# A change to a kernel

A Trainium2 kernel in raw Bass. Each change is traced through the code before it is run; then its result is given, and at the end why.

## The inputs

From the reference program:

~~~python
D_MODEL = 1024
BATCH = 1
SEQ = 512
DEPTH = 2
GRID_W = 64
CTX_LEN = 256
N_MIXERS = 2
N_CONV_LAYERS = (DEPTH + 1) // 2
N_ATTN_LAYERS = DEPTH // 2
CONV_WIDTH = 31
HEAD_DIM = 64
N_HEADS = D_MODEL // HEAD_DIM
N_KV_HEADS = N_HEADS // 4
GQA_GROUP = N_HEADS // N_KV_HEADS
QKV_DIM = (N_HEADS + 2 * N_KV_HEADS) * HEAD_DIM
WINDOW = 128
BLOCK = 128
ROPE_BASE = 10000.0
D_FF = 2816
FFN_CONV_WIDTH = 3
EPS = 1e-6
NEG = -1e30
DEPTH_2 = 1
MIX_WIDTH = D_MODEL
ATTN_HEADS = 6
ATTN_KV_HEADS = 2
ATTN_GROUP = ATTN_HEADS // ATTN_KV_HEADS
ATTN_WIDTH = ATTN_HEADS * HEAD_DIM
ATTN_KV_WIDTH = ATTN_KV_HEADS * HEAD_DIM
BLOCK_Q = 128
N_BUCKETS = 32
MAX_EXACT = N_BUCKETS // 2
MAX_DISTANCE = WINDOW
RWKV_HEADS = 6
RWKV_HEAD_DIM = 64
RWKV_WIDTH = RWKV_HEADS * RWKV_HEAD_DIM
D_DECAY_LORA = 32
D_AAA_LORA = 32
D_MV_LORA = 16
D_GATE_LORA = 64
RWKV_SHIFT_COLS = 3 * RWKV_WIDTH + D_DECAY_LORA + D_AAA_LORA + D_GATE_LORA
MEM_TOKENS = 256
MEM_HEADS = 4
CONV_WIDTH_2 = 3
def setup_inputs(seed=0):
    out = dict(first_inputs(seed))
    for name, value in second_inputs(seed + 1).items():
        if name != "x":
            out[name + "_2"] = value
    return out
def setup_inputs(seed=0):
    import zlib
    import numpy as np
    out = dict(_drawn_inputs(seed))
    spreads = {}
    factors = {'norm1_g': 3.09,
     'conv_b_pw1': 8.0,
     'conv_b_dw': 4.605,
     'conv_ln_g': 2.749,
     'conv_ln_b': 7.936,
     'conv_b_pw2': 4.519,
     'attn_sink': 64.0,
     'ffn_b_dw': 4.151,
     'attn_q_norm_2': 5.678,
     'attn_k_norm_2': 5.225,
     'attn_sinks_2': 41.488,
     'rwkv_w2_2': 8.394,
     'rwkv_k_k_2': 26.946,
     'rwkv_ln_b_2': 33.91,
     'mem_norm_g_2': 6.989,
     'mem_q_norm_2': 8.0,
     'mem_k_norm_2': 8.0,
     'conv_b_2': 11.91,
     'rel_bias_2': 4.381,
     'rwkv_a2_2': 3.026,
     'rwkv_k_a_2': 4.545,
     'rwkv_ln_w_2': 6.387,
     'ffn_norm_g_2': 2.743}
    for name, (base, spread) in spreads.items():
        noise = np.random.default_rng([zlib.crc32(name.encode()), seed]).standard_normal(out[name].shape)
        drawn = base * np.exp(spread * noise) if base else spread * noise
        out[name] = jnp.asarray(drawn.astype(out[name].dtype))
    for name, factor in factors.items():
        out[name] = (out[name] * factor).astype(out[name].dtype)
    return out
~~~

## The kernel

This version passes the check below. Parts that the changes do not touch are left out, as marked.

~~~python
from contextlib import ExitStack
import concourse.bass as bass
from concourse import mybir
import numpy as np
P = 128
D = 1024
KD = D // P
SEQ = 512
CTX = 256
TOK = SEQ + CTX
DFF = 2816
FT = DFF // P
HALF = FT // 2
# ... lines 14 to 19 stand in the diff
KAPPA = float(np.exp(-0.5))
NEG = -1e30
F32 = mybir.dt.float32
F32R = mybir.dt.float32r
# ... lines 24 to 28 left out
def done(n):
    return n + LEAD
# ... lines 31 to 39 left out
COL, _n = {}, 0
for _name, _rows in PARAM_ROWS:
    COL[_name] = _n
    _n += _rows
N_ROWS = _n
PT = -(-N_ROWS // P)
# ... lines 46 to 54 left out
Q0, ROWS_OF, _q = {}, {}, 0
ROWS_AT = []
for _name, _chunks, _rows in STREAMS:
    Q0[_name], ROWS_OF[_name] = _q, _rows
    ROWS_AT += [_rows] * _chunks
    _q += _chunks
N_CHUNKS = dict((s[0], s[1]) for s in STREAMS)
Q_ALL = _q
ADA_FIRST = 2 * D // 256
NORMS = ["n10", "ln", "n20", "n11", "n21"]
NN = {s: i for i, s in enumerate(NORMS)}
def constants():
    eye = np.eye(P, dtype=np.float32)
    ones = np.ones((P, P), np.float32)
# ... lines 69 to 76 left out
    high = np.zeros((P, P), np.float32)
# ... lines 78 to 83 left out
    row, col = (pos // 64).astype(np.float32), (pos % 64).astype(np.float32)
# ... lines 85 to 87 left out
    before = np.where(k >= q, 0.0, NEG).astype(np.float32)
    after = np.where(k <= q, 0.0, NEG).astype(np.float32)
# ... lines 90 to 99 left out
    second = np.concatenate([low, high, anti, tri, mask] + levels, 1)
# ... lines 101 to 112 left out
class Program:
    def __init__(self, nc, ctx, A):
        self.nc, self.A, self.ctx = nc, A, ctx
        base = -(-nc.sbuf_base // 64) * 64
        self.top = base
        def region(nbytes):
            at = self.top
            self.top += -(-nbytes // 64) * 64
            return at
        def at(name, offset, shape, dt=F32):
            return nc.alloc_sbuf_tensor_at(name, [P] + shape, dt, offset=offset)
        self.h = at("h", region(KD * TOK * 4), [KD, TOK])
        r_x = region(2 * KD * TOK * 4)
        self.x_hi = at("x_hi", r_x, [KD, TOK], F32R)
        self.x_lo = at("x_lo", r_x + KD * TOK * 4, [KD, TOK], F32R)
        r_g = region(2 * HALF * TOK * 4)
        self.r_x, self.r_g = r_x, r_g
# ... lines 130 to 144 stand in the diff
        self.sm_neg = at("sm_neg", region(64), [4])
        self.sm_sum = at("sm_sum", region(64), [4])
        self.sm_sink = at("sm_sink", region(64), [4])
        self.sm_den = at("sm_den", region(64), [4])
        self.sm_rd = at("sm_rd", region(64), [4])
        self.nsinks = at("nsinks", region(24 * 4), [24])
        self.cend = at("cend", region(48 * 4), [4, 3, 4])
        self.gn = at("gn", region(6 * 6 * 4), [6, 6])
        self.fmg = at("fmg", region(32), [KD])
        self.mod_rows_at = region(4 * 256 * 4)
        self.mod_rows = at("mod_rows", self.mod_rows_at, [4 * 256])
# ... lines 156 to 165 left out
        self.mod_t = at("mod_t", r_s + 6 * ln, [2, P])
        self.x_rows = at("x_rows", r_g, [6, D])
        self.p_rows = at("p_rows", r_g + 6 * D * 4, [PT, P])
# ... lines 169 to 182 left out
        self.ada_first = [ada_x[:, i, :, :] for i in range(6)] + [ada_tail[:, i, :, :] for i in range(2)]
        self.ada_ring = [ada_tail[:, i, :, :] for i in range(2)] + [ada_s[:, i, :, :] for i in range(2)]
        self.vp = at("vp", r_g, [KD, self.vw])
        self.cv = at("cv", r_g + KD * self.vw * 4, [KD, TOK])
# ... lines 187 to 221 left out
        self.bias = nxt("bias", [6, 2 * P])
# ... lines 223 to 254 left out
        self.at = at
        self.ps = ctx.enter_context(nc.psum_tensor("ps", [P, 4096], F32))
    def sem(self, name, counting=True):
        return self.ctx.enter_context(self.nc.semaphore(name))
    def pair(self, n, lo=0, hi=TOK):
        return self.ps[:, n * 1024 + lo:n * 1024 + hi]
    def col(self, name, r=0):
        c = COL[name] + r
        return self.prm[:, c:c + 1]
# ... lines 264 to 275 left out
def build(nc, A, out, stop=None):
    with ExitStack() as ctx:
        build_in(nc, ctx, A, out, stop)
def build_in(nc, ctx, A, out, stop):
# ... lines 280 to 285 stand in the diff
    s_ada = [sem(f"s_ada{i}", False) for i in range(ADA_FIRST)]
    s_mod = sem("s_mod", False)
    s_modt = sem("s_modt", False)
    s_ring = [sem(f"s_ring{i}", False) for i in range(4)]
    s_kf = sem("s_kf", False)
    s_mem = sem("s_mem", False)
    s_out = sem("s_out", False)
    hi_ready = sem("hi_ready")
    lo_ready = sem("lo_ready")
    tile_done = sem("tile_done")
    evac = sem("evac")
    ada_used = sem("ada_used")
    start_t = sem("start_t")
    start_c = sem("start_c")
    zero_ready = sem("zero_ready")
    sc_ready = sem("sc_ready")
    mod_rows = sem("mod_rows")
    mod_t = sem("mod_t")
# ... lines 304 to 306 left out
    stat_ready = sem("stat_ready")
# ... lines 308 to 312 left out
    h_ready = sem("h_ready")
    gate_ready = sem("gate_ready")
    v_ready = sem("v_ready")
# ... lines 316 to 321 stand in the diff
    silu_ready = sem("silu_ready")
    prod_ready = sem("prod_ready")
    ghi_ready = sem("ghi_ready")
    g_ready = sem("g_ready")
    f_res = sem("f_res")
    rope_r = sem("rope_r")
    rope_c = sem("rope_c")
    turn_t = sem("turn_t")
    turn_c = sem("turn_c")
    att_s = sem("att_s")
# ... lines 332 to 334 left out
    att_t = sem("att_t")
    att_ea = sem("att_ea")
    att_ed = sem("att_ed")
    att_o = sem("att_o")
# ... lines 339 to 348 left out
    order = ["start", "ada", "n10", "pw1", "ln", "pw2", "n20", "ffn0", "n11", "qkv", "attn", "wo",
             "n21", "ffn1", "final", "mix", "w_in", "mixers", "w_out", "ffn2_norm", "ffn2"]
    if stop:
        order = order[:order.index(stop) + 1]
# ... lines 353 to 357 left out
    q_end = sum(N_CHUNKS[s] for s in used_streams)
# ... lines 359 to 400 left out
    def low_stream(pool, name, first=0, last=None):
        K, q0 = ROWS_OF[name], Q0[name]
        n, full = N_CHUNKS[name], N_CHUNKS[name] // 4
        def one(it, u):
            slot = (q0 + u) % 2
            pool.wait_ge(hi_ready, done(q0 + 4 * it + u + 1))
            pool.tensor_tensor(M.w_lo[:, slot, 0:K * P], M.raw[:, slot, 0:K * P],
                               M.w_hi[:, slot, 0:K * P].bitcast(F32), ALU.subtract).then_inc(lo_ready, 1)
        if last is not None:
            for i in range(first, last):
                one(i // 4, i % 4)
            return
        if full >= 2:
            with pool.Fori(0, full) as it:
                for u in range(4):
                    one(it, u)
        else:
            full = 0
        for i in range(4 * full, n):
            one(i // 4, i % 4)
    def high(act, name, it, u):
        q0 = Q0[name]
        if isinstance(it, int):
            q = q0 + 4 * it + u + 2
            if q >= q_end:
                return
            K = ROWS_AT[q]
        else:
            K = ROWS_OF[name]
        slot = (q0 + u) % 2
        act.wait_ge(s_raw[slot], raw_count(q0, it, u + 2))
        act.wait_ge(tile_done, done(q0 + 4 * it + u + 1))
        act.activation(M.w_hi[:, slot, 0:K * P], M.raw[:, slot, 0:K * P], ACT.Copy).then_inc(hi_ready, 1)
    def high_first(act):
        for q in range(min(2, q_end)):
            act.wait_ge(s_raw[q], 16)
            act.activation(M.w_hi[:, q, 0:ROWS_AT[q] * P], M.raw[:, q, 0:ROWS_AT[q] * P], ACT.Copy)\
                .then_inc(hi_ready, 1)
    LAT, BOTH, MEM = [(0, SEQ)], [(0, SEQ), (SEQ, CTX)], [(SEQ, CTX)]
# ... lines 440 to 446 left out
        slot, pair = (q0 + u) % 2, PW1_PAIR[u] if name == "pw1" else (q0 + u) % 4
# ... lines 448 to 460 left out
    def products(pe, name, it, u, segs, from_g=0):
        chunk_start(pe, name, it, u)
        for n, (t0, tn) in enumerate(segs):
            for k in range(ROWS_OF[name]):
                if from_g and n == 0 and u == 0 and isinstance(it, int) and it == 0:
                    pe.wait_ge(g_ready, done(from_g - HALF + k + 1))
                mm = tile_products(pe, name, u, t0, tn, k)
        mm.then_inc(tile_done, 1)
    LAG = 3
    def first_two(pe, name, segs, norm, between=None):
        for step in range(KD + LAG):
            for u, k in ((0, step), (1, step - LAG)):
# ... lines 473 to 482 left out
                if k == KD - 1:
                    mm.then_inc(tile_done, 1)
                    if u == 0 and between:
                        between()
    def peeled_chunks(eng, n):
        full = (n - 2) // 4
        for u in range(4):
            yield 0, u
        if full >= 3:
            with eng.Fori(1, full) as it:
                for u in range(4):
                    yield it, u
        else:
            full = 1
        for i in range(4 * full, n):
            yield i // 4, i % 4
    def stream_pe(pe, name, segs_of, from_g=0, norm=None, between=None):
        if norm:
            first_two(pe, name, segs_of(0, 0), norm, between)
        for it, u in peeled_chunks(pe, N_CHUNKS[name]) if norm else chunks(pe, N_CHUNKS[name]):
            if norm and isinstance(it, int) and it == 0 and u < 2:
# ... lines 504 to 510 stand in the diff
            if name.endswith("norm_2") and r == 1:
                c = COL[name]
                for half in (0, 1):
                    sp.dma_start(M.p_rows[c % P:c % P + 1, c // P, half * HD:(half + 1) * HD], src)\
                        .then_inc(s_cst, 16)
                continue
            dims = " ".join(f"d{i}" for i in range(len(src.shape)))
            flat = src.rearrange(f"{dims} -> ({dims})") if len(src.shape) > 1 else src
            flat = flat.rearrange("(r c) -> r c", c=P)
            r0 = 0
            while r0 < r:
                c = COL[name] + r0
                n = min(r - r0, P - c % P)
                sp.dma_start(M.p_rows[c % P:c % P + n, c // P, :], flat[r0:r0 + n, :]).then_inc(s_cst, 16)
# ... lines 525 to 534 stand in the diff
    def ada_load(sp, it, n, layer, column):
        sp.wait_ge(ada_used, done(12 * it + (ADA_FIRST + n - 3)))
        sp.dma_start(M.ada_ring[n % 4], ada_src[:, layer, :, bass.ds(column, 256)]).then_inc(s_ring[n % 4], 16)
    def pw1_sp(sp):
        def w(it, u):
            q0 = Q0["pw1"]
            if 4 * it + u >= 2 if isinstance(it, int) else True:
                sp.wait_ge(lo_ready, done(q0 + 4 * it + u - 1))
            c = column("pw1", it, u)
            if not isinstance(c, int):
                c = sp.snap(c)
            sp.dma_start(M.raw[:, (q0 + u) % 2, 0:KD * P].rearrange("p (k c) -> p k c", c=P),
                         w_src["pw1"][:, :, bass.ds(c, P)]).then_inc(s_raw[(q0 + u) % 2], 16)
# ... lines 548 to 552 left out
        sp.wait_ge(ada_used, done(ADA_FIRST))
        first(0)
        first(1)
        sp.wait_ge(x_ready, done(8))
# ... lines 557 to 561 left out
        with sp.Fori(0, 2) as it:
            for u in range(4):
                w(it + 1, u)
                for n in range(3 * u - 3, 3 * u + 3) if u % 2 else ():
                    ada_load(sp, it + 1, n, 1, sp.snap(it * (12 * 256) + n * 256))
        w(3, 0)
        w(3, 1)
        for n in range(4):
# ... lines 570 to 617 stand in the diff
        pe.wait_ge(mod_rows, done(MOD_GROUPS if second else 2))
        pe.wait_ge(s_modt, 32 if not second else 64)
        for s in (0, 1):
# ... lines 621 to 656 stand in the diff
            dve.tensor_tensor(M.mods[:, lo:hi, s], M.pair(3, s * n + lo, s * n + hi),
                              M.prm[:, COL["ada_b"] + lo:COL["ada_b"] + hi], ALU.add)
    def norm_gains(dve, l, w):
        m0 = 48 * l + 8 * (1 + 3 * w)
        for s in (0, 1):
            c = COL[("norm1_g", "norm2_g")[w]] + 8 * l
            dve.scalar_tensor_tensor(out=M.scg[:, l, w, s, :], in0=M.mods[:, m0:m0 + 8, s], scalar=1.0,
# ... lines 664 to 670 stand in the diff
        norm_gains(dve, 0, 0)
        dve.tensor_tensor(M.fmg[:, :], M.prm[:, COL["final_g"]:COL["final_g"] + KD],
                          M.prm[:, COL["mix_norm_g_2"]:COL["mix_norm_g_2"] + KD], ALU.mult)
        dve.drain().then_inc(mod_ready, 1)
    def ada_rest_dve(dve):
        dve.wait_ge(mod_t, done(2))
# ... lines 677 to 691 left out
    NORM_Q = {"n10": 0, "ln": Q0["pw2"], "n20": Q0["up00"], "n11": Q0["qkv"], "n21": Q0["up10"]}
    NORM_H = {"n10": "start", "n20": "pw2", "n11": "down01", "n21": "wo"}
# ... lines 694 to 697 left out
        return [(0, 0, SEQ)] + ([(1, SEQ, TOK)] if w == TOK else [])
    def norm_source(eng, name, k):
        if name == "ln":
# ... lines 701 to 707 stand in the diff
    mem_ready = sem("mem_ready")
    mem_t = sem("mem_t")
    def norm_pair(name):
        return 1 if name == "n10" else (NORM_Q[name] + 2) % 4
    def norm_pe(pe, name):
        i, pair, w = NN[name], norm_pair(name), NORM_W[name]
        pe.wait_ge(evac, done(NORM_Q[name]))
        pe.wait_ge(sq_used, done(7 * i + 7))
        for t0, tn in (BOTH if w == TOK else LAT):
            mm = pe.matmul(M.pair(pair, t0, t0 + tn), ones, M.n_t[:, 0, t0:t0 + tn], start=True, stop=True)
        mm.then_inc(stat_ready, 1)
    EARLY = {"pw2": "n20", "down01": "n11", "wo": "n21"}
    def square_act(act, name, k):
        i, w = NN[name], NORM_W[name]
        src = norm_source(act, name, k)
        if k == 0:
            act.wait_ge(x_ready, done(8 * i))
            if name == "n11":
                act.wait_ge(g_ready, done(HALF * 2))
# ... lines 727 to 730 left out
        dst = M.n_sq[:, k % 2, 0:w] if k else M.n_t[:, 0, 0:w]
        act.activation(dst, src, ACT.Square).then_inc(sq_ready, 1)
    def add_square_dve(dve, name, k):
# ... lines 734 to 739 left out
        dve.tensor_tensor(M.n_t[:, 0, 0:w], M.n_sq[:, k % 2, 0:w], M.n_t[:, 0, 0:w], ALU.add).then_inc(sq_used, 1)
    def early_act(act, stream, m):
        if stream in EARLY and m:
            square_act(act, EARLY[stream], m - 1)
        if stream == "down11":
            if m < KD:
                act.wait_ge(mem_t, done(m + 1))
                act.activation(M.h[:, m, SEQ:TOK], M.pair(m % 4, SEQ, SEQ + CTX), ACT.Copy).then_inc(mem_ready, 1)
# ... lines 748 to 764 left out
            self.high, self.x, self.sq, self.sum = (sem(f"{name}_{x}") for x in ("high", "x", "sq", "sum"))
# ... lines 766 to 770 left out
    mix_stat, mix_t, mix_sd = sem("mix_stat"), sem("mix_t"), sem("mix_sd")
    ffn2_stat, ffn2_sd = sem("ffn2_stat"), sem("ffn2_sd")
    scaled = sem("scaled")
    def parts_act(act, X, k):
        t0, t1 = X.cols
# ... lines 776 to 787 left out
        for n, g in enumerate(X.squares):
            dst = M.n_sq if k else M.n_t
            ins = act.activation(dst[:, n, t0:t1], M.h[:, k, t0:t1], ACT.Square, scale=g(k) if g else 1.0)
        ins.then_inc(X.sq, 1)
    def parts_dve(dve, X, k):
        t0, t1 = X.cols
# ... lines 794 to 801 left out
        for n in range(len(X.squares)):
            ins = dve.tensor_tensor(M.n_t[:, n, t0:t1], M.n_sq[:, n, t0:t1], M.n_t[:, n, t0:t1], ALU.add)
# ... lines 804 to 806 left out
    def mix_stats_pe(pe):
# ... lines 808 to 811 left out
        pe.matmul(odd_bank("w_in", 1, CTX), ones, M.n_t[:, 0, SEQ:TOK], start=True, stop=True).then_inc(mix_stat, 1)
    def mix_stats_act(act):
        act.wait_ge(mix_t, done(1))
        act.activation(M.rt[:, :], M.rt[:, :], ACT.Sqrt, scale=1.0 / D, bias=eps2_col).then_inc(mix_sd, 1)
        act.activation(M.r1[:, :], odd_bank("w_in", 2), ACT.Sqrt, scale=1.0 / D, bias=eps_col)
        act.activation(M.rm[:, :], odd_bank("w_in", 1, CTX), ACT.Sqrt, scale=1.0 / D, bias=eps_col).then_inc(mix_sd, 1)
    def mix_stats_dve(dve):
        dve.wait_ge(mix_stat, done(1))
        dve.tensor_scalar(M.rt[:, :], odd_bank("w_in", 2), EPS, None, ALU.mult)
        dve.drain()
        dve.tensor_tensor(M.rt[:, :], odd_bank("w_in", 3), M.rt[:, :], ALU.add).then_inc(mix_t, 1)
# ... lines 823 to 825 left out
    def ffn2_stats_pe(pe):
        pe.wait_ge(FFN2.sum, done(7))
        pe.matmul(odd_bank("up20", 2), ones, M.n_t[:, 0, 0:SEQ], start=True, stop=True).then_inc(ffn2_stat, 1)
    def ffn2_stats_act(act):
        act.wait_ge(ffn2_stat, done(1))
        act.activation(M.rt[:, :], odd_bank("up20", 2), ACT.Sqrt, scale=1.0 / D, bias=eps_col).then_inc(ffn2_sd, 1)
# ... lines 832 to 835 left out
    def norm_act(act, name):
        i, pair, w = NN[name], norm_pair(name), NORM_W[name]
# ... lines 838 to 840 left out
        act.wait_ge(stat_ready, done(i + 1))
        act.activation(M.n_y[:, 0, 0:w], M.pair(pair, 0, w), ACT.Sqrt, scale=1.0 / D, bias=eps_col)\
            .then_inc(rms_ready, 1)
        if name == "n10":
# ... lines 845 to 850 stand in the diff
            if k >= 2:
                act.wait_ge(x_ready, done(8 * i + k - 1))
            else:
                act.wait_ge(rstd_ready, done(i + 1))
            fn = ACT.Silu if name == "ln" else ACT.Identity
            dst = M.n_y[:, k % 2, :]
            for s, t0, t1 in norm_segs(name):
                scale, shift = scale_of(name, k, s)
                ins = act.activation(dst[:, t0:t1], M.n_t[:, k % 2, t0:t1], fn, scale=scale, bias=shift)
            act.drain()
            act.activation(M.x_hi[:, k, 0:w], M.n_y[:, k % 2, 0:w], ACT.Copy).then_inc(y_ready, 1)
    def norm_dve(dve, name):
        i, pair, w = NN[name], norm_pair(name), NORM_W[name]
# ... lines 864 to 875 left out
        for k in range(KD):
            src = norm_source(dve, name, k)
            dve.tensor_tensor(M.n_t[:, k % 2, 0:w], M.pair(pair, 0, w), src, ALU.mult).then_inc(t_ready, 1)
            if k:
                low(k - 1)
        low(KD - 1)
    def prime(eng, sems):
# ... lines 883 to 889 stand in the diff
                continue
            c = COL[name]
            n += (c + r - 1) // P - c // P + 1
        return n
    rows_out = M.at("rows_out", M.r_g, [4, D])
    out_t = sem("out_t")
    out_c = sem("out_c")
    h_count = {"start": "start", "ada": "start", "n10": "start", "pw1": "start", "ln": "start", "pw2": "pw2",
               "n20": "pw2", "ffn0": "down01", "n11": "down01", "qkv": "down01", "attn": "down01", "wo": "wo",
               "n21": "wo", "ffn1": "down11", "final": "final", "mix": "final", "w_in": "final",
               "mixers": "final", "w_out": "w_out", "ffn2_norm": "w_out", "ffn2": "down21"}
    def finish_pe(pe):
        pe.wait_ge(h_ready, done(H[h_count[order[-1]]]))
        pe.wait_ge(evac, done(q_end))
        pe.wait_ge(x_ready, done(8 * sum(st in NN for st in order)))
        for t in range(SEQ // P):
            for k in range(KD):
                mm = pe.transpose(M.pair(t, k * P, (k + 1) * P), M.h[:, k, t * P:(t + 1) * P], ident)
            mm.then_inc(out_t, 1)
    def finish_dve(dve):
        for t in range(SEQ // P):
            dve.wait_ge(out_t, done(t + 1))
            dve.tensor_copy(M.rows_out_t[:, t, :], M.pair(t, 0, D)).then_inc(out_c, 1)
    def finish_sp(sp):
        for t in range(SEQ // P):
            sp.wait_ge(out_c, done(t + 1))
            sp.dma_start(out[0, t * P:(t + 1) * P, :], M.rows_out_t[:, t, :]).then_inc(s_out, 16)
        sp.wait_ge(s_out, 16 * (SEQ // P))
    M.rows_out_t = rows_out
    eps_col = M.one[:, 0:1]
    eps2_col = M.one[:, 3:4]
# ... lines 921 to 960 stand in the diff
            act.wait_ge(tile_done, done(Q0["pw1"] + i + 1))
            if j >= 2:
                act.wait_ge(v_ready, done(j - 1))
            act.activation(M.gate[:, slot, :], M.pair(pair_g), ACT.Sigmoid,
                           bias=M.col("conv_b_pw1", j + 8)).then_inc(gate_ready, 1)
# ... lines 966 to 968 left out
        copy_conv(act, 7)
    def group_step(g):
        it, c = g // 3, g % 3
# ... lines 972 to 990 stand in the diff
        for k in range(KD):
            dve.scalar_tensor_tensor(out=M.cv[:, k, :], in0=M.pair(pair), scalar=-1.0 / D, in1=M.cv[:, k, :],
                                     op0=ALU.mult, op1=ALU.add).then_inc(cv_cent, 1)
    def pw2_act(act):
        q0 = Q0["pw2"]
        for m in range(8):
            high(act, "pw2", m // 4, m % 4)
            act.wait_ge(tile_done, done(q0 + m + 1))
            for s, (t0, tn) in enumerate(BOTH):
                o = M.pair((q0 + m) % 4, t0, t0 + tn)
                ins = act.activation(o, o, ACT.Identity, scale=M.mods[:, 16 + m, s:s + 1],
                                     bias=M.b2g1[:, s, m:m + 1])
            ins.then_inc(f_res, 1)
            early_act(act, "pw2", m)
        early_act(act, "pw2", 8)
    def pw2_dve(dve):
        q0 = Q0["pw2"]
        for m in range(8):
            dve.wait_ge(f_res, done(m + 1))
            dve.tensor_tensor(M.h[:, m, :], M.pair((q0 + m) % 4), M.h[:, m, :], ALU.add).then_inc(evac, 1)
# ... lines 1011 to 1021 left out
    def up_act(act, b, hf, w):
# ... lines 1023 to 1025 left out
        for it, u in chunks(act, 2 * HALF):
# ... lines 1027 to 1036 left out
            for t, pr, dst in ((0, pa, M.f_a), (1, pb, M.f_b)):
                ins = act.activation(dst[:, slot, 0:w], M.pair(pr, 0, w), ACT.Identity,
# ... lines 1039 to 1045 left out
    def up_dve(dve, b, hf, w):
# ... lines 1047 to 1050 left out
        for it, u in chunks(dve, 2 * HALF):
            if b == 2:
                o = M.pair((q0 + u) % 4, 0, w)
                dve.wait_ge(tile_done, done(q0 + 4 * it + u + 1))
                ins = dve.tensor_tensor(o, o, M.rt[:, :], ALU.mult)
# ... lines 1056 to 1063 left out
            for n, tap in enumerate(t for t in range(3) if SHIFTS[b][t]):
# ... lines 1065 to 1067 left out
                for t, pr, dst in ((0, pa, M.f_a), (1, pb, M.f_b)):
                    for t0, t1 in segs:
                        o0, o1 = (t0 - sh, t1) if sh < 0 else (t0, t1 - sh)
                        ins = dve.scalar_tensor_tensor(
# ... lines 1072 to 1083 left out
        for it, u in chunks(act, N_CHUNKS[name]):
# ... lines 1085 to 1088 left out
    def down_dve(dve, b, hf, w):
        name = f"down{b}{hf}"
        q0 = Q0[name]
        for m in range(8):
            dve.wait_ge(tile_done, done(q0 + m + 1))
            for s, (t0, tn) in enumerate(BOTH if w == TOK else LAT):
                o = M.h[:, m, t0:t0 + tn]
                src = M.pair((q0 + m) % 4, t0, t0 + tn)
# ... lines 1097 to 1140 left out
    def att_pe(pe, X):
# ... lines 1142 to 1149 left out
        def turn(u):
            x = X.units[u]
            pe.wait_ge(att_n, done(X.u0 + u + 1))
            for m, (k0, nk, _) in enumerate(x.parts):
                j = X.piece[u] + m
                if j >= 3:
                    eng, count = X.pieces[j - 3]
# ... lines 1157 to 1188 left out
        for m, (k0, nk, by) in enumerate(x.parts):
# ... lines 1190 to 1378 left out
        before, after = M.fr[:, 2 * P:3 * P], M.fr[:, 3 * P:4 * P]
# ... lines 1380 to 1466 left out
    T_S = Steps("step_t", [f"head{i}" for i in range(6)] + ["rr", "head6", "head7", "kd", "vt", "mv", "bias"]
                + [f"z{n}" for n in N4] + [f"a{c}" for c in C3] + ["kk0", "bonus0"] + [f"g{c}" for c in C3]
                + ["cum0", "cum1", "cum2", "kk1", "bonus1", "kk2", "bonus2"]
                + [x for n in N4 for x in tensor_steps(n)] + ["x03", "u3", "y3", "yt3"])
# ... lines 1471 to 1481 left out
    P_S = Steps("step_p", [f"lv{e}{gr}{n}" for n in N4 for e in range(1, 7) for gr in (0, 1)])
# ... lines 1483 to 1558 left out
        for it, u in peeled_chunks(pe, 17):
# ... lines 1560 to 1627 left out
        for it, u in peeled_chunks(dve, 17):
# ... lines 1629 to 1847 left out
        at = (6 + hh % 2) * 512 + (hh // 2) * HD
        return M.ps[:, at:at + HD]
    def bank(b, n=384, at=0):
# ... lines 1851 to 1987 left out
    def rw_act(act):
        def x0(n):
            T_S.after(act, f"x0{n}")
            for p in (0, 1):
                ins = act.activation(of_parity(M.x0[:, :], p), heads(bank(6 + p, 192)), ACT.Copy)
# ... lines 1993 to 1999 left out
        def turned(n):
            T_S.after(act, f"yt{n}")
            for c in C3:
                ins = act.activation(M.y1[:, c, :], bank(6, P, c * P), ACT.Identity,
# ... lines 2004 to 2028 left out
        for step in (x0, u, deviation, turned, high_part):
            step(3)
    def rw_dve(dve):
# ... lines 2032 to 2058 left out
        def state_and_variance(n):
            T_S.after(dve, f"y{n}")
            if n < 3:
# ... lines 2062 to 2065 left out
                for c in C3:
                    src = M.z[:, c, :] if n else ps_s[:, c, :]
                    ins = dve.tensor_scalar(M.z[:, c, :], src, M.cend[:, 3, c, n:n + 1], None, ALU.mult)
# ... lines 2069 to 2087 left out
        def gated(n):
            S_S.after(dve, f"yt{n}")
            for c in C3:
                b = M.h[:, 2 * c + n // 2, SEQ + (n % 2) * P:SEQ + (n % 2 + 1) * P]
                dve.tensor_tensor(M.y1[:, c, :], M.y1[:, c, :], b, ALU.add)
            dve.drain()
            V_S.mark(dve.tensor_tensor(M.y1[:, :, :], M.y1[:, :, :], M.pj[:, 0:3, n * P:(n + 1) * P], ALU.mult), f"y3{n}")
        def low_part(n):
            S_S.after(dve, f"hi{n}")
# ... lines 2097 to 2103 stand in the diff
            for gr in (0, 1):
                inv_start(n, gr)
            for e in range(1, 7):
# ... lines 2107 to 2110 left out
        for step in (state_and_variance, normed, gated, low_part):
            step(3)
    def w_out_dve(dve):
        q0 = Q0["w_out"]
        for m in range(8):
            dve.wait_ge(tile_done, done(q0 + m + 1))
            o = M.h[:, m, 0:SEQ]
            dve.tensor_tensor(o, M.pair((q0 + m) % 4, 0, SEQ), o, ALU.add).then_inc(evac, 1)
# ... lines 2119 to 2121 left out
    M.n_param_dma = count_param_dmas()
    block = ctx.enter_context(nc.Block())
    @block.sync
    def _(sp):
        prime(sp, [])
        start_sp(sp)
        for name in used_streams:
            if name == "pw1":
                pw1_sp(sp)
            else:
                load_stream(sp, name)
# ... lines 2133 to 2139 stand in the diff
        pool.memset(M.one[:, 2:3], 0.0)
# ... lines 2141 to 2149 stand in the diff
                V_S.after(pool, "abc2")
                pool.memset(M.m4[:, :, :, :], 0.0).then_inc(zero_ready, 1)
# ... lines 2152 to 2168 stand in the diff
            if st == "mix":
                mix_stats_act(act)
            if st == "ffn2_norm":
# ... lines 2172 to 2197 left out
            if st in ("ffn0", "ffn1", "ffn2"):
                b, w = int(st[3]), TOK if st == "ffn0" else SEQ
                for hf in (0, 1):
                    up_act(act, b, hf, w)
# ... lines 2202 to 2208 stand in the diff
                mean_pe(pe)
            if st in NN:
                norm_pe(pe, st)
# ... lines 2212 to 2310 left out
~~~

## The check

Each version is built for the chip and then run in the instruction-level simulator with its race detector on. The run must end, and the outputs must be finite and agree with the reference within bounds. A version can fail by a data race, a semaphore race, a deadlock, NaN or inf, wrong values, a read of memory that it has not written, or a refusal by the build. The simulator fills memory that was never written with NaN and refuses most reads of bytes that still belong to an earlier tile. The race detector takes semaphore waits and drains, with what follows from them, as order. Queue order serves between TensorE's matmuls and transposes, except in the row-tile case below; on another engine it does not order a compute instruction's write after an earlier compute instruction's read, whatever the distance. It also counts as data races, when nothing orders them, two engines on one PSUM bank and 32-partition quadrant, reads included; two matmuls from different row tiles of one tiling mode into one bank and quadrant; and two Pool instructions in which different Q7 cores both read or both write the same 16 partitions, the cores being counted from each operand's start partition. A wait on an engine's compute instruction covers its earlier compute instructions. Most reads of SBUF or PSUM bytes last written under another tensor's name are refused, padding included.

## Change 1, to the kernel above

~~~diff
--- before.py
+++ after.py
@@ -14,6 +14,7 @@
 HD = 64
 TAPS = 31
 PAD = TAPS // 2
+PE_TAPS = 4
 EPS = 1e-6
 GN_EPS = 64e-5
 L2_EPS = 1e-12
@@ -130,15 +131,22 @@
         self.g_hi = at("g_hi", r_g, [HALF, TOK], F32R)
         self.g_lo = at("g_lo", r_g + HALF * TOK * 4, [HALF, TOK], F32R)
         w = HALF * P * 4
-        self.raw = at("raw", region(2 * w), [2, HALF * P])
-        self.w_hi = at("w_hi", region(2 * w), [2, HALF * P], F32R)
-        self.w_lo = at("w_lo", region(2 * w), [2, HALF * P], F32R)
+        r_raw, r_whi = region(2 * w), region(2 * w)
+        self.raw = at("raw", r_raw, [2, HALF * P])
+        self.w_hi = at("w_hi", r_whi, [2, HALF * P], F32R)
+        r_wlo = region(2 * w)
+        self.w_lo = at("w_lo", r_wlo, [2, HALF * P], F32R)
+        self.cv_sum = at("cv_sum", r_wlo, [2, HALF * P])[:, :, KD * P:HALF * P]
+        behind_8 = KD * P * 4
+        self.sc32 = at("sc32", r_whi + behind_8, [KD, 32])
+        diag = [at(f"diag{i}", r_raw + i * w + behind_8, [3, P]) for i in (0, 1)]
+        more = at("diag_more", r_whi + w + behind_8, [3, P])
+        self.diag = [[diag[i][:, n, :] for n in range(3)] + [more[:, i, :]] for i in (0, 1)]
         self.prm = at("prm", region(PT * P * 4), [PT * P])
         self.kb = at("kb", region(3 * P * 4), [3 * P])
         self.mods = at("mods", region(96 * 2 * 4), [96, 2])
         self.scg = at("scg", region(64 * 4), [2, 2, 2, KD])
         self.b2g1 = at("b2g1", region(16 * 4), [2, KD])
-        self.sc = at("sc", region(16 * 4), [2 * KD])
         self.sinks = at("sinks", region(24 * 4), [24])
         self.one = at("one", region(32), [8])
         self.sm_max = at("sm_max", region(64), [4])
@@ -280,6 +288,7 @@
     M = Program(nc, ctx, A)
     sem = M.sem
     ident, ones, head1 = M.kb[:, 0:P], M.kb[:, P:2 * P], M.kb[:, 2 * P:3 * P]
+    s_kb = sem("s_kb", False)
     s_cst = sem("s_cst", False)
     s_rows = sem("s_rows", False)
     s_raw = [sem(f"s_raw{i}", False) for i in range(2)]
@@ -316,6 +325,9 @@
     tap_done = sem("tap_done")
     cv_ready = sem("cv_ready")
     cv_cent = sem("cv_cent")
+    diag_ready = sem("diag_ready")
+    pe_taps = sem("pe_taps")
+    cv_sum = sem("cv_sum")
     mu_ready = sem("mu_ready")
     mid_ready = sem("mid_ready")
     taps_ready = sem("taps_ready")
@@ -504,7 +516,7 @@
                 continue
             products(pe, name, it, u, segs_of(it, u), from_g)
     def start_sp(sp):
-        sp.dma_start(M.kb[:, :], A["k_base"]).then_inc(s_cst, 16)
+        sp.dma_start(M.kb[:, :], A["k_base"]).then_inc(s_kb, 16)
         sp.wait_ge(zero_ready, done(1))
         for name, r in PARAM_ROWS:
             src = A[name]
@@ -525,10 +537,10 @@
                 r0 += n
         sp.dma_start(M.sinks[:, 0:16], A["attn_sink"][0:1, :].to_broadcast([P, 16])).then_inc(s_cst, 16)
         sp.dma_start(M.sinks[:, 16:22], A["attn_sinks_2"][0:1, :].to_broadcast([P, 6])).then_inc(s_cst, 16)
-        sp.dma_start(M.x_rows[:, 0:4, :], A["x"][0].rearrange("(t p) d -> p t d", p=P)).then_inc(s_rows, 16)
-        sp.dma_start(M.x_rows[:, 4:6, :], A["ctx"][0].rearrange("(t p) d -> p t d", p=P)).then_inc(s_rows, 16)
-    cond = M.sc[:, :].rearrange("p (s k) -> p k s", s=2)
     ada_src = A["ada_w"].rearrange("l (kt p) c -> p l kt c", p=P)
+    def rows_load(act):
+        act.dma_start(M.x_rows[:, 0:4, :], A["x"][0].rearrange("(t p) d -> p t d", p=P)).then_inc(s_rows, 16)
+        act.dma_start(M.x_rows[:, 4:6, :], A["ctx"][0].rearrange("(t p) d -> p t d", p=P)).then_inc(s_rows, 16)
     def ada_first_load(act):
         for n in range(ADA_FIRST):
             act.dma_start(M.ada_first[n], ada_src[:, 0, :, n * 256:(n + 1) * 256]).then_inc(s_ada[n], 16)
@@ -570,48 +582,59 @@
             ada_load(sp, 3, n, 0, (ADA_FIRST + 12 + n) * 256)
         for u in (2, 3):
             w(3, u)
+    PRM_BANKS = (6, 7, 4)
     def start_pe(pe):
+        pe.wait_ge(s_kb, 16)
+        pe.wait_ge(s_rows, 32)
+        for k in range(KD):
+            if k >= 3:
+                pe.wait_ge(start_c, done(k - 2))
+            for t in range(6):
+                mm = pe.transpose(M.pair(k % 3, t * P, (t + 1) * P), M.x_rows[:, t, k * P:(k + 1) * P], ident)
+            mm.then_inc(start_t, 1)
         pe.wait_ge(s_cst, 16 * M.n_param_dma)
         for t in range(PT):
-            bank = t // 4
-            mm = pe.transpose(M.ps[:, bank * 512 + (t % 4) * P:bank * 512 + (t % 4 + 1) * P],
-                              M.p_rows[:, t, :], ident)
+            if t == 8:
+                pe.wait_ge(start_c, done(6))
+            at = PRM_BANKS[t // 4] * 512 + t % 4 * P
+            mm = pe.transpose(M.ps[:, at:at + P], M.p_rows[:, t, :], ident)
             if t % 4 == 3 or t == PT - 1:
                 mm.then_inc(start_t, 1)
-        pe.wait_ge(s_rows, 32)
+    def start_act(act):
         for k in range(KD):
-            pair = (k + 2) % 3
-            if k >= 1:
-                pe.wait_ge(start_c, done(k + 1))
-            for t in range(6):
-                mm = pe.transpose(M.pair(pair, t * P, (t + 1) * P), M.x_rows[:, t, k * P:(k + 1) * P], ident)
-            mm.then_inc(start_t, 1)
-    def start_act(act):
-        act.wait_ge(start_t, done(1))
-        act.activation(M.prm[:, 0:512], M.ps[:, 0:512], ACT.Copy).then_inc(start_c, 1)
-        act.wait_ge(start_t, done(2))
-        act.activation(M.prm[:, 512:1024], M.ps[:, 512:1024], ACT.Copy).then_inc(start_c, 1)
-        act.wait_ge(start_t, done(3))
-        act.activation(M.prm[:, 1024:PT * P], M.ps[:, 1024:PT * P], ACT.Copy).then_inc(start_c, 1)
-        act.wait_ge(start_c, done(3))
-        act.activation(M.sc[:, :], M.prm[:, COL["c"]:COL["c"] + 16], ACT.Silu).then_inc(sc_ready, 1)
-        for k in range(KD):
-            act.wait_ge(start_t, done(4 + k))
-            act.activation(M.h[:, k, :], M.pair((k + 2) % 3), ACT.Copy).then_inc(start_c, 1)
+            act.wait_ge(start_t, done(k + 1))
+            act.activation(M.h[:, k, :], M.pair(k % 3), ACT.Copy).then_inc(start_c, 1)
+        for n, bank in enumerate(PRM_BANKS):
+            act.wait_ge(start_t, done(KD + n + 1))
+            w = min(512, PT * P - 512 * n)
+            act.activation(M.prm[:, 512 * n:512 * n + w], M.ps[:, bank * 512:bank * 512 + w], ACT.Copy)\
+                .then_inc(start_c, 1)
+        act.wait_ge(start_c, done(KD + 3))
+        act.wait_ge(zero_ready, done(2))
+        act.activation(M.sc32[:, :, 0:2].rearrange("p k s -> p s k"),
+                       M.prm[:, COL["c"]:COL["c"] + 16].rearrange("p (s k) -> p s k", s=2), ACT.Silu)\
+            .then_inc(sc_ready, 1)
     mod_dram = nc.dram_tensor("mod_scratch", (2, 2 * 6 * D), F32, kind="Internal").ap()
     MOD_GROUPS = 2 + 10
+    def mods_at(g):
+        return (6 + g % 2) * 512 + g // 2 % 2 * 256
     def ada_products(pe, weights, n):
-        c = n // 4
+        g = n // 4
+        if n % 4 == 0 and g >= 2:
+            pe.wait_ge(mod_rows, done(g - 1))
+        at = mods_at(g) + n % 4 // 2 * P
         for k in range(KD):
-            mm = pe.matmul(M.ps[32 * c:32 * c + 2, 3 * 1024 + (n % 4) * 256:3 * 1024 + (n % 4 + 1) * 256],
-                           cond[:, k, :], weights[:, k, :], start=(k == 0), stop=(k == KD - 1),
-                           tile_position=(0, 32 * c))
-        mm.then_inc(ada_used, 1)
+            for q in range(4):
+                mm = pe.matmul(M.ps[32 * q:32 * q + 32, at:at + P], M.sc32[:, k, :],
+                               weights[q // 2][:, k, q % 2 * P:(q % 2 + 1) * P], start=(k == 0), stop=(k == KD - 1),
+                               tile_position=(0, 32 * q))
+        mm.then_inc(ada_used, 2)
     def ada_pe(pe):
         pe.wait_ge(sc_ready, done(1))
-        for n in range(ADA_FIRST):
+        for n in range(0, ADA_FIRST, 2):
             pe.wait_ge(s_ada[n], 16)
-            ada_products(pe, M.ada_first[n], n)
+            pe.wait_ge(s_ada[n + 1], 16)
+            ada_products(pe, M.ada_first[n:n + 2], n)
         turn_mods_pe(pe, 0)
     def turn_mods_pe(pe, second):
         n = 96 if second else 16
@@ -621,36 +644,47 @@
             mm = pe.transpose(M.pair(3, s * n, (s + 1) * n), M.mod_t[0:n, s, :], ident[0:n, 0:n])
         mm.then_inc(mod_t, 1)
     def group_act(act, g, layer, column):
-        c = g if g < 2 else (g - 2) % 3
         act.wait_ge(ada_used, done(4 * g + 4))
-        if g >= 2:
-            act.wait_ge(s_mod, 16 * g)
-        r = slice(32 * c, 32 * c + 2)
-        act.activation(M.mod_rows[r, :], M.ps[r, 3 * 1024:4 * 1024], ACT.Copy).then_inc(mod_rows, 1)
+        if g >= 4:
+            act.wait_ge(s_mod, 64 * (g - 3))
+        rows_ = M.mod_rows[:, g % 4 * 256:(g % 4 + 1) * 256]
+        act.activation(rows_, M.ps[:, mods_at(g):mods_at(g) + 256], ACT.Copy).then_inc(mod_rows, 1)
         act.wait_ge(mod_rows, done(g + 1))
         at = layer * 6 * D + column
-        act.dma_start(mod_dram[:, at:at + 1024], M.mod_rows[r, :]).then_inc(s_mod, 16)
+        dst = mod_dram[:, at:at + 1024].rearrange("s (j q c) -> s q j c", j=2, q=4)
+        for q in range(4):
+            act.dma_start(dst[:, q, :, :], rows_[32 * q:32 * q + 2, :].rearrange("s (j c) -> s j c", j=2))\
+                .then_inc(s_mod, 16)
     def mods_back_act(act, second):
         n = 96 if second else 16
-        act.wait_ge(s_mod, 16 * (MOD_GROUPS if second else 2))
+        act.wait_ge(s_mod, 64 * (MOD_GROUPS if second else 2))
         if second:
             act.wait_ge(v_ready, done(7))
         for s in (0, 1):
             act.dma_start(M.mod_t[0:n, s, :], mod_dram[s:s + 1, 0:n * P].rearrange("o (m p) -> (o m) p", p=P))\
                 .then_inc(s_modt, 16)
+    def taps_pe(pe, j):
+        pe.wait_ge(v_ready, done(j + 1))
+        pe.wait_ge(diag_ready, done(j + 1))
+        for tap in range(PE_TAPS):
+            for t0, t1, at in ((0, SEQ, VLAT), (SEQ, TOK, VCTX)):
+                mm = pe.matmul(M.pair(j % 2, t0, t1), M.diag[j % 2][tap],
+                               M.vp[:, j, at - PAD + tap:at - PAD + tap + t1 - t0], start=(tap == 0),
+                               stop=(tap == PE_TAPS - 1))
+        mm.then_inc(pe_taps, 1)
     def pw1_pe(pe):
         first_two(pe, "pw1", BOTH, "n10")
-        for it, u in peeled_chunks(pe, 16):
-            peeled = isinstance(it, int)
-            if not (peeled and 4 * it + u < 2):
+        for i in range(16):
+            it, u = i // 4, i % 4
+            if i >= 2:
                 products(pe, "pw1", it, u, BOTH)
             if u % 2 == 0:
                 continue
-            for n in range(3 * u - 3, 3 * u + 3) if not peeled or it < 3 else range(4 if u == 1 else 0):
-                if n % 4 == 0:
-                    pe.wait_ge(mod_rows, done(3 * it + n // 4))
-                pe.wait_ge(s_ring[n % 4], 16 * (3 * it + n // 4 + 1))
-                ada_products(pe, M.ada_ring[n % 4], n)
+            for n in range(12 * it + 3 * u - 3, min(12 * it + 3 * u + 3, 40), 2):
+                for m in (n, n + 1):
+                    pe.wait_ge(s_ring[m % 4], 16 * (m // 4 + 1))
+                ada_products(pe, M.ada_ring[n % 4:n % 4 + 2], ADA_FIRST + n)
+            taps_pe(pe, i // 2)
         turn_mods_pe(pe, 1)
     def add_mods(dve, lo, hi, n):
         for s in (0, 1):
@@ -664,7 +698,6 @@
                                      in1=M.prm[:, c:c + 8], op0=ALU.add, op1=ALU.mult)
     def ada_dve(dve):
         dve.wait_ge(mod_t, done(1))
-        dve.wait_ge(start_c, done(3))
         add_mods(dve, 0, 16, 16)
         dve.tensor_scalar(M.nsinks[:, 0:22], M.sinks[:, 0:22], -1.0, None, ALU.mult)
         dve.drain()
@@ -701,7 +734,7 @@
             eng.wait_ge(cv_cent, done(k + 1))
             return M.cv[:, k, 0:TOK]
         if name == "n10":
-            eng.wait_ge(start_c, done(3 + k + 1))
+            eng.wait_ge(start_c, done(k + 1))
         else:
             eng.wait_ge(h_ready, done(H[NORM_H[name]] - 8 + k + 1))
         return M.h[:, k, 0:NORM_W[name]]
@@ -845,6 +878,7 @@
             for g in (0, 1):
                 group_act(act, g, 0, g * 1024)
             mods_back_act(act, 0)
+            high_first(act)
             act.wait_ge(mod_ready, done(1))
         for k in range(KD):
             act.wait_ge(t_ready, done(8 * i + k + 1))
@@ -883,7 +917,7 @@
         for s_ in sems:
             eng.drain().then_inc(s_, LEAD)
     def count_param_dmas():
-        n = 1 + 2
+        n = 2
         for name, r in PARAM_ROWS:
             if name.endswith("norm_2") and r == 1:
                 n += 2
@@ -921,40 +955,45 @@
     gn_eps_col = M.one[:, 1:2]
     zero_col = M.one[:, 2:3]
     VLAT, VCTX = PAD, SEQ + 3 * PAD
+    DVE_TAPS = TAPS - PE_TAPS
+    NEXT_AT = 18
     def pw1_dve(dve):
         q0 = Q0["pw1"]
         cw = COL["conv_w_dw"]
-        for j in range(8):
-            pair = j % 2
+        def gated(j):
             dve.wait_ge(tile_done, done(q0 + 2 * j + 2))
             dve.wait_ge(gate_ready, done(j + 1))
-            dve.wait_ge(zero_ready, done(2))
             for t0, t1, at in ((0, SEQ, VLAT), (SEQ, TOK, VCTX)):
-                ins = dve.scalar_tensor_tensor(out=M.vp[:, j, at:at + t1 - t0], in0=M.pair(pair, t0, t1),
+                ins = dve.scalar_tensor_tensor(out=M.vp[:, j, at:at + t1 - t0], in0=M.pair(j % 2, t0, t1),
                                                scalar=M.col("conv_b_pw1", j), in1=M.gate[:, j % 2, t0:t1],
                                                op0=ALU.add, op1=ALU.mult)
             ins.then_inc(v_ready, 1)
+        dve.wait_ge(zero_ready, done(3))
+        gated(0)
+        for j in range(8):
             dve.wait_ge(v_ready, done(j + 1))
-            for tap in range(TAPS):
+            dve.wait_ge(pe_taps, done(j + 1))
+            for i in range(DVE_TAPS):
+                if i == NEXT_AT and j < 7:
+                    gated(j + 1)
+                tap = PE_TAPS + i
                 for n, (t0, t1, at) in enumerate(((0, SEQ, VLAT), (SEQ, TOK, VCTX))):
                     src = M.vp[:, j, at - PAD + tap:at - PAD + tap + t1 - t0]
                     w = M.prm[:, cw + tap * 8 + j:cw + tap * 8 + j + 1]
-                    o = M.pair(pair, t0, t1)
-                    step = 2 * (TAPS * j + tap) + n
-                    if tap == 0:
-                        ins = dve.tensor_scalar(o, src, w, M.col("conv_b_dw", j), ALU.mult, ALU.add)
-                    else:
+                    o = M.pair(j % 2, t0, t1)
+                    step = 2 * (DVE_TAPS * j + i) + n
+                    if i:
                         dve.wait_ge(tap_done, done(step - 1))
-                        ins = dve.scalar_tensor_tensor(out=o, in0=src, scalar=w, in1=o, op0=ALU.mult, op1=ALU.add)
-                    ins.then_inc(tap_done, 1)
+                    dve.scalar_tensor_tensor(out=o, in0=src, scalar=w, in1=o, op0=ALU.mult, op1=ALU.add)\
+                        .then_inc(tap_done, 1)
     def pw1_act(act):
         for i in range(16):
             it, u = i // 4, i % 4
-            high(act, "pw1", it, u)
             for g in range(10):
                 if group_step(g) == i:
                     layer, column = ((0, 2048 + g * 1024) if g < 3 else (1, (g - 3) * 1024) if g < 9 else (0, 5 * D))
                     group_act(act, g + 2, layer, column)
+            high(act, "pw1", it, u)
             if u % 2 == 0:
                 continue
             j, slot, pair_g = i // 2, (i // 2) % 2, PW1_PAIR[u]
@@ -972,19 +1011,49 @@
         return 4 * it + (2, 4, 5)[c]
     def copy_conv(act, j):
         pair = j % 2
-        act.wait_ge(tap_done, done(2 * TAPS * (j + 1)))
-        act.activation(M.cv[:, j, :], M.pair(pair), ACT.Copy).then_inc(cv_ready, 1)
+        act.wait_ge(tap_done, done(2 * DVE_TAPS * (j + 1)))
+        act.activation(M.cv[:, j, :], M.pair(pair), ACT.Identity, bias=M.col("conv_b_dw", j)).then_inc(cv_ready, 1)
         act.wait_ge(cv_ready, done(j + 1))
         act.drain().then_inc(evac, 2)
     def mean_pe(pe):
         pair = Q0["pw2"] % 4
-        pe.wait_ge(evac, done(Q0["pw2"]))
-        for k in range(KD):
-            pe.wait_ge(cv_ready, done(k + 1))
-            for t0, tn in BOTH:
-                mm = pe.matmul(M.pair(pair, t0, t0 + tn), ones, M.cv[:, k, t0:t0 + tn],
-                               start=(k == 0), stop=(k == KD - 1))
+        pe.wait_ge(evac, done(Q0["pw2"] - 4))
+        pe.wait_ge(cv_sum, done(6))
+        for t0, t1, half in ((0, 384, 0), (384, SEQ, 1), (SEQ, TOK, 1)):
+            pe.matmul(M.pair(pair, t0, t1), ones, M.cv_sum[:, half, t0 - 384 * half:t1 - 384 * half], start=t0 != 384,
+                      stop=False, skip_group_check=True)
+        pe.wait_ge(cv_ready, done(KD))
+        for t0, tn in BOTH:
+            mm = pe.matmul(M.pair(pair, t0, t0 + tn), ones, M.cv[:, KD - 1, t0:t0 + tn], start=False, stop=True,
+                           skip_group_check=True)
         mm.then_inc(mu_ready, 1)
+    def diag_pool(pool, j):
+        if j >= 2:
+            pool.wait_ge(pe_taps, done(j - 1))
+        for tap in range(PE_TAPS):
+            c = COL["conv_w_dw"] + tap * 8 + j
+            ins = pool.tensor_scalar(M.diag[j % 2][tap], ident, M.prm[:, c:c + 1], None, ALU.mult)
+        ins.then_inc(diag_ready, 1)
+    def cv_sum_pool(pool, j):
+        def halves(k):
+            return M.cv[:, k, :].rearrange("p (a b) -> p a b", a=2)
+        if j < 1:
+            return
+        pool.wait_ge(cv_ready, done(j + 1))
+        if j == 1:
+            pool.tensor_tensor(M.cv_sum, halves(0), halves(1), ALU.add).then_inc(cv_sum, 1)
+            return
+        pool.wait_ge(cv_sum, done(j - 1))
+        pool.tensor_tensor(M.cv_sum, M.cv_sum, halves(j), ALU.add).then_inc(cv_sum, 1)
+    def pw1_pool(pool):
+        pool.wait_ge(start_c, done(3 + KD))
+        for j in range(8):
+            diag_pool(pool, j)
+            low_stream(pool, "pw1", 2 * j, 2 * j + 2)
+            cv_sum_pool(pool, j - 2)
+        low_stream(pool, "pw2", 0, 2)
+        cv_sum_pool(pool, 6)
+        low_stream(pool, "pw2", 2, 8)
     def mean_dve(dve):
         pair = Q0["pw2"] % 4
         dve.wait_ge(mu_ready, done(1))
@@ -2097,7 +2166,7 @@
             V_S.mark(dve.tensor_tensor(M.x_lo[:, 3:6, n * P:(n + 1) * P], M.y1[:, :, :],
                                        M.x_hi[:, 3:6, n * P:(n + 1) * P].bitcast(F32), ALU.subtract), f"lo{n}")
         of_last = {1: state_and_variance, 2: normed, 3: gated, 4: low_part}
-        dve.wait_ge(zero_ready, done(3))
+        dve.wait_ge(zero_ready, done(4))
         for n in N4:
             for gr in (0, 1):
                 masked(n, gr)
@@ -2133,7 +2202,7 @@
         finish_sp(sp)
     @block.gpsimd
     def _(pool):
-        prime(pool, [P_S.sem, lo_ready, zero_ready])
+        prime(pool, [P_S.sem, lo_ready, zero_ready, diag_ready, cv_sum])
         pool.memset(M.p_rows[:, PT - 1, :], 0.0)
         pool.memset(M.one[:, 0:1], EPS)
         pool.memset(M.one[:, 1:2], GN_EPS)
@@ -2141,9 +2210,9 @@
         pool.memset(M.one[:, 3:4], EPS * EPS)
         pool.memset(M.one[:, 4:8], 0.0)
         pool.drain().then_inc(zero_ready, 1)
-        if "pw1" in order:
-            pool.wait_ge(start_c, done(3 + KD))
-            pool.memset(M.vp[:, :, :], 0.0).then_inc(zero_ready, 1)
+        pool.memset(M.sc32[:, :, :], 0.0).then_inc(zero_ready, 1)
+        pool.wait_ge(start_c, done(3 + KD))
+        pool.memset(M.vp[:, :, :], 0.0).then_inc(zero_ready, 1)
         for name in used_streams:
             if name == "w_out":
                 low_stream(pool, name, 0, 2)
@@ -2152,17 +2221,19 @@
                 rw_pool(pool)
                 low_stream(pool, name, 2, 8)
                 continue
-            low_stream(pool, name)
+            if name == "pw1":
+                pw1_pool(pool)
+            elif name != "pw2":
+                low_stream(pool, name)
     @block.scalar
     def _(act):
         prime(act, [mod_rows, hi_ready, start_c, sc_ready, sq_ready, rms_ready, y_ready, gate_ready, cv_ready,
                     mid_ready, silu_ready, ghi_ready, f_res, mem_ready, MIX.high, MIX.sq, MEMO.high, MEMO.sq, FFN2.high, FFN2.sq, mix_sd,
                     ffn2_sd, turn_c, fr_ready, q_hi, att_p, att_ea, att_h, S_S.sem])
+        rows_load(act)
         ada_first_load(act)
         act.wait_ge(zero_ready, done(1))
         start_act(act)
-        if q_end:
-            high_first(act)
         for st in order:
             if st == "final":
                 tables_act(act)
@@ -2202,7 +2273,7 @@
                     plain_high(act, f"down{b}{hf}")
     @block.tensor
     def _(pe):
-        prime(pe, [mod_t, tile_done, ada_used, start_t, stat_ready, mu_ready, mem_t, out_t, mix_stat, ffn2_stat, rope_r, turn_t, att_s, att_t, att_o, T_S.sem])
+        prime(pe, [pe_taps, mod_t, tile_done, ada_used, start_t, stat_ready, mu_ready, mem_t, out_t, mix_stat, ffn2_stat, rope_r, turn_t, att_s, att_t, att_o, T_S.sem])
         start_pe(pe)
         for st in order:
             if st == "ln":
~~~

### Trace

1. The hunks, in order:
   - PE_TAPS=4 is added. New aliases sit behind 8 rows of `raw`, `w_hi`, `w_lo`: `cv_sum`, `sc32`, `diag0/1`, `diag_more`. `sc` goes.
   - New semaphores are `s_kb`, `diag_ready`, `pe_taps`, `cv_sum`.
   - The `k_base` load counts on `s_kb`, and the x/ctx loads move to the ACT queue.
   - Start transposes turn x first (pairs 0..2), then the parameters in banks 6, 7, 4. `start_c` is renumbered.
   - Ada products use four column tiles in banks 6/7, a ring of four `mod_rows` slots, and four DMAs per group on `s_mod`.
   - Four conv taps run on PE, 27 on DVE, with `gated(j+1)` interleaved. `group_act` goes ahead of `high`.
   - The mean uses a Pool sum of `cv`. `zero_ready` gains one step. `high_first` moves into n10.

2. Space of the aliases. One slot is 11*128*4 = 5632 bytes, and 8 rows take 4096, leaving 1536. `sc32` is 8*32*4 = 1024. `diag0/1` and `diag_more` are 3*512 = 1536 each. `cv_sum` takes columns 1024..1407 in each slot, 384 = 768/2. All fit. Pw1 and pw2 touch only K=8 rows, so no name is overwritten while in use.

3. `zero_ready`. The increments are the drain 1, `sc32` 2, `vp` 3, `m4` 4. The waits are done(1) in `start_sp` and before `start_act`, done(2) before Silu, done(3) before `gated(0)`, done(4) in the mixer. They match. The `vp` memset waits for `start_c` 11, when `x_rows` and `p_rows` in the same region have been consumed.

4. Start. PE k=3 reuses pair 0 after done(1); k=7 uses pair 1 after done(5), which covers k=4. Bank 4 belongs to pair 2, last used by k=5. At t=8 the wait is done(6), exactly that copy. Banks 6 and 7 are untouched before. `s_cst` lost the kb load and `count_param_dmas` went from 3 to 2, so the full count still holds. The removed `start_c` wait in `ada_dve` is covered: `mod_t` follows `mod_rows`, which follows `sc_ready`, which follows done(11).

5. Ada products. Are rows 2..31 of a quadrant unwritten when ACT copies all 128 partitions? `sc32` has 32 columns, zeroed then partly filled, so each tile writes 32 partitions. The column is j*512 + q*128 + c, which agrees with `"s (j q c) -> s q j c"`. All four tiles have row position 0 and differ in quadrant, so no pair of row tiles meets in a bank. Each `start` clears only its own bank and quadrant, and the n%4=0 half is complete when the n%4=2 half starts.

6. Bank turns. Group 4 (bank 6) waits `mod_rows` done(3), so group 2, last in bank 6, is copied. Group 6 starts at n=16, in i=5, and waits done(5), group 4, run by ACT at `group_step(2)` = 5 before `high`. ACT reaches it with `tile_done` of chunk 4, which PE has issued. No cycle. Ring load N=5 waits `ada_used` 10, reached by pair (0,1). Last trip i=13: n=36..39, the four final loads.

7. PE taps. `taps_pe(j)` waits `v_ready`, so DVE has read pair j%2 before PE overwrites it, and DVE waits `pe_taps` before accumulating. `diag_pool(2)` waits `pe_taps` done(1) before rewriting `diag0`. The tap step with i>0 waits done(step-1), which includes step-2, the same segment. `copy_conv(0)` waits 54 = 2*27. `gated(7)` runs inside j=6. These close on their own waits.

8. Mean. Pair 0 was last used by j=6, while `evac` is awaited only to 12, which covers j=5. Does ACT still read it? `cv_sum` done(6) follows the Pool add for j=6, which waits `cv_ready` done(7), the copy out of pair 0. Bank 0 gets start=True at 0:384 and start=False at 384:512, where the bits are clear, so it overwrites. Bank 1 gets its own start. The last `cv` row is added with start=False. Sound.

9. The `mod_rows` ring. The old code waited `act.wait_ge(s_mod, 16 * g)`, the full count of everything issued. The new code is `if g >= 4: act.wait_ge(s_mod, 64 * (g - 3))`, with each group adding four DMAs of 16. Question: does the value identify the group g-4 whose slot is rewritten?
   - g=4: the wait is 64, g=5: the wait is 128. `mods_back_act` has already waited 64*2 = 128 when only groups 0 and 1 were issued, so both are exact.
   - g=6: the wait is 192, and slot 2 held group 2. By then groups 2, 3, 4 and 5 have been issued, 384 in all. From the known 128, the 64 missing may come from group 3's four DMAs, or from parts of several.
   - g=11: the wait is 512, with 704 issued; slot 3 held group 7, while groups 8..10 may supply the count.

10. Does anything else order group 2's DMAs? All are on the ACT queue, but the Trainium skill's "DMA: Bandwidth & Descriptors" says completion is not FIFO per issuing engine, and that two DMAs in flight sharing one semaphore can pass an intermediate wait before the first has landed. The slow progress of pw1 makes early completion likely in time, yet gives no semaphore order. No other printed wait touches `s_mod` until `mods_back_act(act, 1)` with 64*12, after all groups. The rest keep exact counts: `s_raw` and `s_ring` are split by slot, `s_ada` by load, and `s_cst`, `s_rows`, `s_out` are awaited in full. So the wait at g=6 can be met by different increments, and behind it the copy into slot 2 is unordered with a DMA read.

11. Weighing. The layouts, the banks and the new counting semaphores trace clean, and no deadlock appears. The one fault is the intermediate wait on `s_mod` from g=6 on, present on every schedule as a matter of order. It would be met first as a semaphore race at the wait, with the data race on `mod_rows` behind it. Whether same-queue DMAs are taken as ordered is the remaining doubt. The forecast is a semaphore race.

Verdict before the run: it fails with a semaphore race (chance of passing: 22 in 100).

### Result

The version failed with a semaphore race.

~~~text
SemaphoreRace: Activation (I-2008) waits for semaphore $113 s_mod >= 192, which can be met by Activation (I-1941) (incremented it to 144), Activation (I-1942) (incremented it to 160), Activation (I-1943) (incremented it to 176), Activation (I-1944) (incremented it to 192) and also by Activation (I-1989) (incremented it to 336), Activation (I-1990) (incremented it to 352), Activation (I-1991) (incremented it to 368), Activation (I-1992) (incremented it to 384): on hardware the wait may pass after either.
~~~

## Trying a fix

Steps 9 and 10 found it. In the message, 144 to 192 are group 2's four DMAs and 336 to 384 are group 5's, both before group 6's wait for 192 on `s_mod`. Each `mod_rows` slot needs its own count, with both `mods_back_act` waits split alike.

~~~diff
--- before.py
+++ after.py
@@ -294,5 +294,5 @@
     s_raw = [sem(f"s_raw{i}", False) for i in range(2)]
     s_ada = [sem(f"s_ada{i}", False) for i in range(ADA_FIRST)]
-    s_mod = sem("s_mod", False)
+    s_mod = [sem(f"s_mod{i}", False) for i in range(4)]
     s_modt = sem("s_modt", False)
     s_ring = [sem(f"s_ring{i}", False) for i in range(4)]
@@ -647,5 +647,5 @@
         act.wait_ge(ada_used, done(4 * g + 4))
         if g >= 4:
-            act.wait_ge(s_mod, 64 * (g - 3))
+            act.wait_ge(s_mod[g % 4], 64 * (g // 4))
         rows_ = M.mod_rows[:, g % 4 * 256:(g % 4 + 1) * 256]
         act.activation(rows_, M.ps[:, mods_at(g):mods_at(g) + 256], ACT.Copy).then_inc(mod_rows, 1)
@@ -655,8 +655,9 @@
         for q in range(4):
             act.dma_start(dst[:, q, :, :], rows_[32 * q:32 * q + 2, :].rearrange("s (j c) -> s j c", j=2))\
-                .then_inc(s_mod, 16)
+                .then_inc(s_mod[g % 4], 16)
     def mods_back_act(act, second):
         n = 96 if second else 16
-        act.wait_ge(s_mod, 64 * (MOD_GROUPS if second else 2))
+        for i in range(4 if second else 2):
+            act.wait_ge(s_mod[i], 64 * (MOD_GROUPS // 4 if second else 1))
         if second:
             act.wait_ge(v_ready, done(7))
~~~

Group g now waits for all that its slot has been given: 64 for g=4..7 and 128 for g=8..11. The next DMAs on that semaphore follow the wait. The returns need 64 on two slots, then 192 on all four, since twelve groups fill each slot three times. Three semaphores are added, from number 113 of the 256 on the core, of which some are reserved. The remaining risk is a later fault in the conv or mean path that this stop hid, or a left-out use of `s_mod`. Chance of passing: 77 in 100.

The patched version passed the check.

The run confirms that a count for each slot removes the race and that the build accepts three more semaphores; the patched version was not run on a chip. The patch cures the fault and keeps the ring of four slots, so no overlap is given up. Two wordings need correcting: 113 in "from number 113" is the number of `s_mod`, not a total, and "needs its own count" is too strong, since a wait for 64 * g would also do, with less overlap.

## Why change 1 failed

A wait for a count on a semaphore shared by DMAs is sound when each increment that it leaves uncounted is ordered after the wait, or after the increments that it counts. Asking for everything issued so far meets this when the waiting engine issues all of these DMAs itself, as ACT does here, and a value that an earlier sound wait already guarantees is safe too. Group 6's wait has neither: group 5's DMAs are issued before it and are not ordered after group 2's. The Trainium skill's "DMA: Bandwidth & Descriptors" gives the rule behind this: completion is not FIFO per issuing engine. Before the change, `16 * g` was such a full count. A chip is exposed too: the ACT copy could overwrite rows that a DMA still reads (not run).

The trace in hindsight. The forecast was right. Steps 9 and 10 decided it, and both hold: the count of what is awaited against what is issued, and the rule on DMA completion order. The message settles the doubt left in step 11: for this wait, the increments of DMAs issued on one queue do not count as ordered. Where step 9 offered group 3's DMAs or parts of several groups, the message names group 5's, the last issued before the wait. The data race on `mod_rows` is not named by the message; the patched version passes without it, since its slot wait is a full count. The closings in steps 2 to 8 agree with that pass, as the patched version keeps those lines.

To carry over. When a change lets more DMAs stay in flight on one semaphore, compare each wait with the total issued by then: unless it is the full count, or already guaranteed by an earlier wait, or the increments beyond it are ordered after those it counts, it does not say which DMA has landed, even on one issuing queue.
